# A change to a kernel

A Trainium2 kernel in Tile. Each change is traced through the code before it is run; then its result is given, and at the end why.

## The inputs

From the reference program:

~~~python
D_MODEL = 1024
BATCH = 1
SEQ = 512
DEPTH = 2
DEC_BATCH = 1
DEC_SEQ = 512
PAST_LEN = 128
GRID_W = 64
QBLK = 128
N_MEM = 256
EPS = 1e-6
ROPE_THETA = 10000.0
A_HEADS = 8
A_KV_HEADS = 2
A_GROUP = A_HEADS // A_KV_HEADS
A_DIM = 64
B_HEADS = 4
B_DIM = 64
B_VDIM = 2 * B_DIM
A_Q = A_HEADS * A_DIM
A_KV = A_KV_HEADS * A_DIM
B_QK = B_HEADS * 2 * B_DIM
B_V = B_HEADS * B_VDIM
EVEN_IN = A_Q + 2 * A_KV + 2 * B_QK + B_V
EVEN_MIX = A_HEADS * A_DIM + B_HEADS * B_VDIM
C_HEADS = 16
C_Q_RANK = 384
C_KV_RANK = 256
C_NOPE = 64
C_ROPE = 32
C_VDIM = 64
ODD_IN = C_Q_RANK + C_KV_RANK + C_ROPE
C_MIX = C_HEADS * C_VDIM
X_HEADS = 4
X_DIM = D_MODEL // X_HEADS
D_FF = ((-(-8 * D_MODEL // 3) + 255) // 256) * 256
N_EVEN = (DEPTH + 1) // 2
N_ODD = DEPTH // 2
kernel_name = 'hybrid_gqa_diff_mla_encoder'
~~~

The reference program's inputs, by name, type and shape:

~~~text
x_prompt: float32 [1, 512, 1024]
x_sample: float32 [1, 512, 1024]
mem_prompt: float32 [1, 256, 1024]
mem_sample: float32 [1, 256, 1024]
norm_mix: float32 [2, 1024]
e_w_in: float32 [1, 1024, 2304]
e_q_norm: float32 [1, 64]
e_k_norm: float32 [1, 64]
e_lam_q1: float32 [1, 64]
e_lam_k1: float32 [1, 64]
e_lam_q2: float32 [1, 64]
e_lam_k2: float32 [1, 64]
e_subln: float32 [1, 128]
e_w_out: float32 [1, 1024, 1024]
o_w_in: float32 [1, 1024, 672]
o_q_norm: float32 [1, 384]
o_kv_norm: float32 [1, 256]
o_w_uq: float32 [1, 384, 1536]
o_w_ukv: float32 [1, 256, 2048]
o_w_out: float32 [1, 1024, 1024]
norm_cross: float32 [2, 1024]
norm_mem: float32 [2, 1024]
w_cq: float32 [2, 1024, 1024]
w_ckv: float32 [2, 1024, 2048]
w_co: float32 [2, 1024, 1024]
norm_ffn: float32 [2, 1024]
w_gu: float32 [2, 1024, 5632]
w_down: float32 [2, 2816, 1024]
final_norm: float32 [1024]
~~~

## The kernel

This version passes the check below. Parts that the changes do not touch are left out, as marked.

~~~python
import math
from itertools import chain
from contextlib import ExitStack
import concourse.bass as bass
import concourse.tile as tile
from concourse import mybir
from concourse._compat import with_exitstack
F32 = mybir.dt.float32
F32R = mybir.dt.float32r
F16 = mybir.dt.float16
I32 = mybir.dt.int32
AF = mybir.ActivationFunctionType
ALU = mybir.AluOpType
AX = mybir.AxisListType
MUL, ADD, SUB = ALU.mult, ALU.add, ALU.subtract
D = 1024
T = 512
KC = 8
NMEM = 256
NFF = 22
EPS = 1e-6
LAM_INIT = 0.8 - 0.6 * math.exp(-0.3 * 0)
MLA_SCALE = 96.0 ** -0.5
SLOPES = [2.0 ** (-2 * (h + 1)) for h in range(4)]
G_MIX, G_CROSS, G_MEM, G_FFN, G_FIN, G_OQ, G_OKV, G_SUB, G_AE, G_AO, G_AK = (
    0, 16, 32, 48, 64, 72, 75, 77, 78, 79, 80)
N_G = 81
@with_exitstack
def trunk_kernel(ctx, tc, xt, memt, gains, lams, w_in0, w_out0, w_in1, w_uq, w_ukv, w_out1,
# ... lines 30 to 32 left out
    PSUM = bass.MemoryType.PSUM
    pool = lambda name, bufs, **k: ctx.enter_context(tc.tile_pool(name=name, bufs=bufs, **k))
# ... lines 35 to 48 left out
    def nm(s):
        uid[0] += 1
        return f"{s}{uid[0]}"
    def u_tile(grp, k, dt=F32R):
        return u2.tile([128, T], dt, tag=f"u{grp}{k // 4}", name=nm("u"))
    def f_tile():
        return f_p.tile([128, T], F32, tag="f", name=nm("f"))
    def psum(p, tag):
        return p.tile([128, T], F32, tag=tag, name=nm(tag))
    pg = lambda: psum(ps_g, "pg")
    pss = lambda: psum(ps_s, "pss")
    pt_ = lambda: psum(ps_t, "pt")
    pa = lambda: psum(ps_a, "pa")
    def raw(ap):
        return ap.bitcast(F32)
    def dram(shape):
        return dr.tile(shape, F32, tag=nm("d"), name=nm("dram"))
    dma = nc.sync.dma_start
    ident = cn.tile([128, 128], F32, name="ident")
    gn = cn.tile([128, N_G], F32, name="gn")
    nc.scalar.dma_start(gn, gains)
    blk = cn.tile([128, 8], F32, name="blk")
    cols = cn.tile([128, 8], F32, name="cols")
# ... lines 72 to 74 left out
    def split(hi, lo, f, eng=None):
        nc.scalar.copy(hi, f)
        (eng or nc.vector).tensor_tensor(out=lo, in0=f, in1=raw(hi), op=SUB)
    def load_w(src, n=1024, first=False):
        r = wr_p.tile([128, 1024], F32, tag="wr", name=nm("wr"))
        h = wh_p.tile([128, 1024], F32R, tag="wh", name=nm("wh"))
        l = wl_p.tile([128, 1024], F32R, tag="wl", name=nm("wl"))
        step = 256 if first else n
        for c in range(0, n, step):
            cs = slice(c, c + step)
            dma(r[:, cs], src[:, cs])
            nc.scalar.copy(h[:, cs], r[:, cs])
            (nc.vector if first else nc.gpsimd).tensor_tensor(out=l[:, cs], in0=r[:, cs],
                                                              in1=raw(h[:, cs]), op=SUB)
        return lambda i, n=1: (h[:, i * 128:(i + n) * 128], l[:, i * 128:(i + n) * 128])
    def gemm(ps, ws, xs):
        n = len(ws)
        for i, ((wh, wl), (xh, xl)) in enumerate(zip(ws, xs)):
            nc.tensor.matmul(ps, lhsT=wh, rhs=xh, start=(i == 0), stop=False)
            nc.tensor.matmul(ps, lhsT=wh, rhs=xl, start=False, stop=False)
            nc.tensor.matmul(ps, lhsT=wl, rhs=xh, start=False, stop=(i == n - 1))
    def newton(ps, n, inv, who=""):
        v = sm.tile([128, 4 if who else 32], F32, tag="v" + who, name=nm("v"), bufs=1)[:, :n]
        y = sm.tile([128, 4 if who else 32], F32, tag="y" + who, name=nm("y"), bufs=1)[:, :n]
        z = sm.tile([128, 4 if who else 32], F32, tag="z" + who, name=nm("z"), bufs=1)[:, :n]
# ... lines 100 to 110 left out
    def rstd(*args, **kw):
        return rstd_begin(*args, **kw)()
    def rstd_begin(ssq, dim, tmp=None, px=pa, who="", fac=None, inv=None, cols=None):
# ... lines 114 to 127 left out
        def end():
            p2 = px()
            for t in range(4):
                ts = slice(t * 128, (t + 1) * 128)
                nc.tensor.transpose(p2[:, ts], e[:, ts], ident)
            r = r_p.tile([128, T], F32, tag="r" + who, name=nm("r"), bufs=1 if who else 4)
            nc.scalar.copy(r, p2)
            return r
        return end
    def rstd_both(ssqs, dim, e):
# ... lines 138 to 147 left out
        for b in range(2):
# ... lines 149 to 152 left out
            r = r_p.tile([128, T], F32, tag="r", name=nm("r"), bufs=4)
# ... lines 154 to 175 left out
    class Stats:
        def __init__(self):
            self.t = None
        def add(self, f, eng=None, sq=None):
            first = self.t is None
            if first:
                self.t = r_p.tile([128, T], F32, tag="ssq", name=nm("ssq"), bufs=2)
            q = self.t if first else f_tile()
            if sq:
                sq.tensor_tensor(out=q, in0=f, in1=f, op=MUL)
            else:
                nc.scalar.activation(q, f, AF.Square)
            if not first:
                self.last = (eng or nc.gpsimd).tensor_tensor(out=self.t, in0=self.t, in1=q, op=ADD)
    def gsplit(f, g, grp, k):
        hi, lo = u_tile(grp, k), u_tile(grp, k)
        nc.scalar.activation(hi, f, AF.Copy, scale=gn[:, g:g + 1])
        nc.vector.scalar_tensor_tensor(out=lo, in0=f, scalar=gn[:, g:g + 1], in1=raw(hi), op0=MUL,
                                       op1=SUB)
        return hi, lo
    def run(gen):
        for _ in gen:
            pass
    def woven(main, fill, ratio):
        due = 0.0
        for c in main:
            yield c
            due += c * ratio
            while due > 0:
                got = next(fill, None)
                if got is None:
                    break
                yield got
                due -= got
    def weave(main, fill, ratio):
        run(woven(main, fill, ratio))
    def until(fill, done):
        while not done():
            next(fill)
    res = [[xt[m][:, b * T:(b + 1) * T] for m in range(KC)] for b in range(2)]
    xs = [[None] * KC, [None] * KC]
    R = [None, None]
    def load_x(at, g, ws):
        st = [Stats(), Stats()]
        for m in range(KC):
            if m == 1:
                ws.append(load_w(w_in0[1], first=True))
            for b in range(2):
                f = u_tile("B", m, F32)
                dma(f, res[b][m])
                if (b, m) == (0, 0):
                    ws.append(load_w(w_in0[0], first=True))
                if (b, m) == (1, 2):
                    dma(ident, ident_d)
                    dma(blk, blk_d)
                xs[b][m] = gsplit(f, g + m, "AC"[b], m)
                st[b].add(f, nc.vector if b else None, nc.gpsimd if b else None)
        R[:] = rstd_both([x.t for x in st], D,
                         at.tile([128, 2 * T], F32, tag="pt", name=nm("e"), bufs=4))
    def spill(b, m, f):
        d = dram([128, T])
        dma(d, f)
        res[b][m] = d
    def new_x(b, m, f, g, st, grp):
        spill(b, m, f)
        st.add(f)
        xs[b][m] = gsplit(f, g + m, grp, m)
    def proj_residual(b, wsrc, os_, put, ms=range(KC)):
        st = Stats()
        for m in ms:
            w = load_w(wsrc[m])
            rt = f_p.tile([128, T], F32, tag="res", name=nm("res"), bufs=1)
            dma(rt, res[b][m])
            p = pg()
            gemm(p, [w(k) for k in range(KC)], os_)
            f = f_tile()
            nc.vector.tensor_tensor(out=f, in0=p, in1=rt, op=ADD)
            put(m, f, st)
            yield 5.2
        R[b] = st
    def next_x(b, g, grp):
        return lambda m, f, st: new_x(b, m, f, g, st, grp)
    rms = [None, None]
    def settle(b, px, fac=None, begin=False):
        if isinstance(R[b], Stats):
            inv = None
            if fac is None:
                inv = rms[b] = sm.tile([128, 4], F32, tag="rms", name=nm("rms"), bufs=2)
            R[b] = rstd_begin(R[b].t, D, px=px, fac=fac, inv=inv)
        if callable(R[b]) and not begin:
            R[b] = R[b]()
    kd = [[None] * KC, [None] * KC]
    vd = [[[None] * 2 for _ in range(4)] for _ in range(2)]
    Rm = [None]
    def mem_norm():
        st = Stats()
        for m in range(KC):
            f = f_tile()
            dma(f, memt[m])
            st.add(f)
            yield
        Rm[0] = rstd_begin(st.t, D, px=pg, cols=mr)
        yield
        Rm[0] = Rm[0]()
# ... lines 280 to 324 left out
    def token_major(hi, lo, f):
        p = pg()
        for t in range(4):
            nc.tensor.transpose(p[:, t * 128:(t + 1) * 128], f[:, t * 128:(t + 1) * 128], ident)
        nc.scalar.copy(hi, p)
        nc.vector.tensor_tensor(out=lo, in0=p, in1=raw(hi), op=SUB)
    def token_major_pair(v0, v1, f, p):
        for t in range(4):
            nc.tensor.transpose(p[:, t * 128:(t + 1) * 128], f[:, t * 128:(t + 1) * 128], ident)
        pv = p.rearrange("p (k v e) -> p k v e", k=4, v=2)
        for v, x in enumerate((v0, v1)):
            xv = x.rearrange("p (k s e) -> p k s e", k=4, s=2)
            nc.scalar.copy(xv[:, :, 0], pv[:, :, v])
            nc.vector.tensor_tensor(out=xv[:, :, 1], in0=pv[:, :, v], in1=raw(xv[:, :, 0]), op=SUB)
    def new_o(of, grp, os_):
        k = len(os_)
        hi, lo = u_tile(grp, k), u_tile(grp, k)
        split(hi, lo, of, nc.gpsimd)
        os_.append((hi, lo))
    def softmax(at, s, n, dist=None, slope=1.0, early=False):
        mn = sm.tile([128, 1], F32, tag="mx", name=nm("mx"))
        su = sm.tile([128, 1], F32, tag="su", name=nm("su"))
        rs = sm.tile([128, 1], F32, tag="rs", name=nm("rs"))
        p = at.tile([128, T], F32, tag="p", name=nm("p"), bufs=3)[:, :n]
# ... lines 349 to 358 left out
    def scale_p(p, rs):
        nc.gpsimd.tensor_scalar(out=p, in0=p, scalar1=rs, scalar2=1.0, op0=MUL, op1=MUL)
    def transpose_p(p, nk, ph, pl):
        t = pt_()
        for k in range(nk):
            nc.tensor.transpose(t[:, k * 128:(k + 1) * 128], p[:, k * 128:(k + 1) * 128], ident)
        tv = t[:, :nk * 128].rearrange("p (k q) -> p k q", k=nk)
        nc.scalar.copy(ph, tv)
        nc.vector.tensor_tensor(out=pl, in0=tv, in1=raw(ph), op=SUB)
    def pt_tiles(at):
        return [at.tile([128, 1024], F32R, tag="pt", name=nm("ptt"), bufs=4) for _ in range(2)]
    def qtile(at):
        return at.tile([128, T], F32R, tag="q", name=nm("q"), bufs=nq[0])
    def ktile(at):
        x = at.tile([128, 2 * T], F32R, tag="kk", name=nm("kk"), bufs=2)
        return x, x[:, :T], x[:, T:]
    nq, nv = [3], [3]
    def vtile(at):
        return at.tile([128, T], F32R, tag="vt", name=nm("vt"), bufs=nv[0])
    def twice(rows, n):
        return rows.unsqueeze(1).broadcast_to([rows.shape[0], 2, n])
    def av64(half, pv, pth, ptl, v):
        o = pv[:, half * 256:(half + 1) * 256]
        for k in range(4):
            vk = v[:, k * 128:(k + 1) * 128]
            nc.tensor.matmul(o, lhsT=vk, rhs=pth[:, k * 256:(k + 1) * 256], start=(k == 0),
                             stop=False)
            nc.tensor.matmul(o, lhsT=vk, rhs=ptl[:, k * 256:(k + 1) * 256], start=False,
                             stop=(k == 3))
    def attend64(at, score, v, of, row, early=False):
        pv = pa()
        for half in range(2):
            pth, ptl = pt_tiles(at)
            for j in range(2):
                t = half * 2 + j
                s = pss()
                score(s, t)
                p, rs = softmax(at, s, T, early=early)
                scale_p(p, rs)
                view = lambda x: x.rearrange("p (k q) -> p k q", k=4)[:, :, j * 128:(j + 1) * 128]
                transpose_p(p, 4, view(pth), view(ptl))
                yield 1.4
            av64(half, pv, pth, ptl, v)
        sh = f_p.tile([128, T], F32, tag="sh", name=nm("sh"), bufs=1)[0:64]
        nc.scalar.copy(sh, pv[64:128])
        nc.vector.tensor_tensor(out=of[row:row + 64], in0=pv[0:64], in1=sh, op=ADD)
    sqA = [[dram([128, 2, 2, T]) for _ in range(2)] for _ in range(2)]
    skA = [dram([64, 2, 2, T]) for _ in range(2)]
    svA = [dram([2, 128, T]) for _ in range(2)]
    sqB = [[dram([128, 2, T]) for _ in range(4)] for _ in range(2)]
    skB = [[dram([128, 2, T]) for _ in range(4)] for _ in range(2)]
    svB = [[dram([2, 128, T]) for _ in range(4)] for _ in range(2)]
    def hl2(at):
        x = at.tile([128, 2 * T], F32R, tag="hl", name=nm("hl"), bufs=2)
        return x, x[:, :T], x[:, T:]
    def tt(eng, out, a, b, op):
        eng.tensor_tensor(out=out, in0=a, in1=b, op=op)
    def in_proj_even(at, first_w):
        cs = at.tile([128, 2 * T], F32, tag="kk", name="ropeA", bufs=2)
        cos, sin = cs[:, :T], cs[:, T:]
        def tmp():
            return at.tile([128, T], F32, tag="p", name=nm("tmp"), bufs=3)
        def hl_():
            return [at.tile([128, T], F32R, tag="vt", name=nm("hl"), bufs=3) for _ in range(2)]
        def tmp2():
            return at.tile([128, T], F32, tag="q", name=nm("tmp"), bufs=nq[0])
        def big():
            return at.tile([128, 1024], F32, tag="pt", name=nm("e"), bufs=4)
        def chunk(m, b, w):
            p = pss() if m == 1 else pg()
            gemm(p, [w(k) for k in range(KC)], xs[b])
            return p
        def rot(a, b_, neg):
            x, y = tmp(), tmp()
            tt(nc.gpsimd, x, a, cos, MUL)
            tt(nc.gpsimd, y, b_, sin, MUL)
            tt(nc.vector, x, x, y, SUB if neg else ADD)
            return x
# ... lines 437 to 476 left out
        for g in range(2):
            eob = []
            for i in range(2):
                w = load_w(w_in0[2 + 2 * g + i])
                e = at.tile([128, 1024], F32, tag="pt", name=nm("eo"), bufs=4)
# ... lines 482 to 494 left out
            for b in range(2):
# ... lines 496 to 499 left out
                for i in range(2):
# ... lines 501 to 505 left out
                    dma(sqA[b][g][:, i, 1], raw(lo))
    def in_proj_diff(at, done):
        def chunk(m, b, w):
            p = pt_() if m == 6 and b else pg()
            gemm(p, [w(k) for k in range(KC)], xs[b])
            return p
# ... lines 512 to 535 left out
    def make_lambda():
        l = f_tile()[:, :256].rearrange("p (i e) -> p i e", i=4)
        dma(l, lams.partition_broadcast(128))
        z = f_tile()[:, :128].rearrange("p (i e) -> p i e", i=2)
        for i in range(2):
            tt(nc.vector, z[:, i], l[:, 2 * i], l[:, 2 * i + 1], MUL)
        s = cn.tile([128, 2], F32, name="lams")
        nc.vector.tensor_reduce(out=s, in_=z, axis=AX.X, op=ADD)
        nc.scalar.activation(s, s, AF.Exp)
        tt(nc.vector, neglam_c, s[:, 1:2], s[:, 0:1], SUB)
        nc.vector.tensor_scalar(out=neglam_c, in0=neglam_c, scalar1=LAM_INIT, scalar2=None, op0=SUB)
        neglam[0] = neglam_c
    nc.vector.tensor_scalar(out=gsub, in0=gn[:, G_SUB:G_SUB + 1], scalar1=1.0 - LAM_INIT,
                            scalar2=None, op0=MUL)
    def attn_gqa(at, b, os_, grp):
        for kv in range(2):
# ... lines 552 to 554 left out
            for pair in range(2):
                of = f_p.tile([128, T], F32, tag="of", name=nm("of"), bufs=1)
# ... lines 557 to 559 left out
                    def score(s, t):
                        lh = q[:, t * 128:(t + 1) * 128]
                        nc.tensor.matmul(s, lhsT=lh, rhs=khh, start=True, stop=False)
                        nc.tensor.matmul(s, lhsT=lh, rhs=kll, start=False, stop=True)
                    yield from attend64(at, score, v, of, 64 * i)
                new_o(of, grp, os_)
    def attn_diff(at, b, tab, h, os_, grp):
        if True:
            vh, vl = vtile(at), vtile(at)
            dma(raw(vh), svB[b][h][0])
            dma(raw(vl), svB[b][h][1])
            st = []
            for c in range(2):
                q, (kk, khh, kll), r0 = qtile(at), ktile(at), 64 * c
                dma(raw(q), sqB[b][h][r0:r0 + 64].rearrange("d s n -> (d s) n"))
                dma(raw(kk), twice(skB[b][h][r0:r0 + 64].rearrange("d s n -> d (s n)"), 2 * T))
                st.append((q, khh, kll))
            pv = pa()
            for half in range(2):
                pth, ptl = pt_tiles(at)
                for j in range(2):
                    t = half * 2 + j
                    pr = []
                    for c in range(2):
                        q, khh, kll = st[c]
                        s = pss()
                        lh = q[:, t * 128:(t + 1) * 128]
                        nc.tensor.matmul(s, lhsT=lh, rhs=khh, start=True, stop=False)
                        nc.tensor.matmul(s, lhsT=lh, rhs=kll, start=False, stop=True)
                        c0 = 384 - 128 * t
                        pr.append(softmax(at, s, T, tab[:, c0:c0 + T], SLOPES[h]))
                    (p0, r0), (p1, r1) = pr
                    scale_p(p0, r0)
                    nc.vector.tensor_scalar(out=r1, in0=r1, scalar1=neglam[0], scalar2=None,
                                            op0=MUL)
                    nc.vector.scalar_tensor_tensor(out=p0, in0=p1, scalar=r1, in1=p0, op0=MUL,
                                                   op1=ADD)
                    view = lambda x: x.rearrange("p (k q) -> p k q", k=4)[:, :, j * 128:
                                                                          (j + 1) * 128]
                    transpose_p(p0, 4, view(pth), view(ptl))
                    yield 2.4
                o = pv[:, half * 256:(half + 1) * 256]
                for k in range(4):
                    gemm_k(o, vh[:, k * 128:(k + 1) * 128], vl[:, k * 128:(k + 1) * 128],
                           pth[:, k * 256:(k + 1) * 256], ptl[:, k * 256:(k + 1) * 256], k == 0,
                           k == 3)
            of = f_p.tile([128, T], F32, tag="of", name=nm("of"), bufs=1)
            nc.scalar.copy(of, pv)
            tmp = lambda: at.tile([128, T], F32, tag="p", name=nm("q"), bufs=3)
            q = tmp()
            nc.scalar.activation(q, of, AF.Square)
            r = rstd(q, 128, tmp, who="a")
            nc.vector.scalar_tensor_tensor(out=of, in0=of, scalar=gsub, in1=r, op0=MUL, op1=MUL)
            new_o(of, grp, os_)
    def gemm_k(o, wh, wl, xh, xl, first, last, **k):
        nc.tensor.matmul(o, lhsT=wh, rhs=xh, start=first, stop=False, **k)
        nc.tensor.matmul(o, lhsT=wh, rhs=xl, start=False, stop=False, **k)
        nc.tensor.matmul(o, lhsT=wl, rhs=xh, start=False, stop=last, **k)
# ... lines 618 to 622 left out
    def mla_in(at):
        cs = at.tile([128, 2 * T], F32, tag="kk", name="ropeK", bufs=2)
# ... lines 625 to 646 left out
        def c_tile(m):
            if m < 3:
                return at.tile([128, 2 * T], F32, tag="pt", name=nm("c"), bufs=4)
            return at.tile([128, T], F32, tag="q", name=nm("c"), bufs=nq[0])
        for lo_m, hi_m, gb, dim in ((0, 3, G_OQ, 384), (3, 5, G_OKV, 256)):
# ... lines 652 to 665 left out
            rs = rstd_both([x.t for x in st], dim,
                           at.tile([128, 2 * T], F32, tag="pt", name=nm("e"), bufs=4))
            for b in range(2):
                r = rs[b]
                for i, f in enumerate(c[b]):
# ... lines 671 to 675 left out
                    hi, lo = u_tile(g_, k_), u_tile(g_, k_)
                    split(hi, lo, f, nc.gpsimd if lo_m and b else None)
                    c_hl[b][lo_m + i] = (hi, lo)
        return c_hl
    def mla_up(at, c_hl, done):
        def qn(w, i, j):
            for b in range(2):
                p = pg()
                gemm(p, [w(i * 3 + k) for k in range(3)], c_hl[b][0:3])
                hl, hi, lo = hl2(at)
                nc.scalar.activation(hi, p, AF.Copy, scale=MLA_SCALE)
                nc.vector.scalar_tensor_tensor(out=lo, in0=p, scalar=MLA_SCALE, in1=raw(hi),
                                               op0=MUL, op1=SUB)
                dma(sqn[b][j], raw(hl))
                yield 1.95
        def keys(w, i, j):
            for b in range(2):
                p = pg()
                gemm(p, [w(i * 2 + k) for k in range(2)], c_hl[b][3:5])
                hl, hi, lo = hl2(at)
                split(hi, lo, p)
                dma(skn[b][j], raw(hl))
                yield 1.4
        def values(w, u):
            wv = [w(4 + 2 * k, 2) for k in range(2)]
            for b in range(2):
                for tp in range(2):
# ... lines 703 to 707 left out
                            gemm_k(p[:, j * 256:(j + 1) * 256], xh, xl, *wv[k], k == 0, k == 1)
                    for j in range(2):
                        t = tp * 2 + j
                        x = at.tile([128, 2 * T], F32R, tag="hl", name=nm("hl"), bufs=2)[:, :T]
                        xv = x.rearrange("p (h s e) -> p h s e", h=4, s=2)
                        pv = p[:, j * 256:(j + 1) * 256].rearrange("p (h e) -> p h e", h=4)
                        nc.scalar.copy(xv[:, :, 0], pv)
                        nc.vector.tensor_tensor(out=xv[:, :, 1], in0=pv, in1=raw(xv[:, :, 0]),
                                                op=SUB)
# ... lines 717 to 719 left out
        def rope_q(g):
            w = load_w(w_uq[4 + g][:, :768], 768)
            cs = at.tile([128, 2 * T], F32, tag="kk", name=nm("ropeC"), bufs=2)
            cos, sin = cs[:, :T], cs[:, T:]
            dma(cos, rope_c[0])
            dma(sin, rope_c[1])
            for b in range(2):
# ... lines 727 to 731 left out
                for i in range(2):
                    x, y = f_tile(), f_tile()
                    tt(nc.vector, x, eo[i], cos, MUL)
                    tt(nc.vector, y, eo[1 - i], sin, MUL)
                    tt(nc.gpsimd, x, x, y, SUB if i == 0 else ADD)
                    hl, hi, lo = hl2(at)
                    split(hi, lo, x)
                    dma(sqr[b][g][:, i], raw(hl))
                yield 3.9
        for u in range(4):
            j = 2 * u
            w = load_w(w_uq[j // 2][:, :768], 768)
            for i in range(2):
                yield from qn(w, i, j + i)
            if u % 2 == 0:
                yield from rope_q(u // 2)
            w = load_w(w_ukv[j // 2])
            for i in range(2):
                yield from keys(w, i, j + i)
            yield from values(w, u)
            done.append(u)
    def mla_kr(at, b):
        kr = at.tile([128, T], F32R, tag="kr", name=nm("kr"), bufs=1)
        dma(raw(kr), skr[b].rearrange("p i s k n -> (p i s k) n"))
        return kr
    def mla_attn(at, b, kr, js, os_, grp):
        for j in js:
            of = f_p.tile([128, T], F32, tag="of", name=nm("of"), bufs=1)
            for i in range(2):
                h = 2 * j + i
                q, (kk, khh, kll), qr, v, r0 = qtile(at), ktile(at), qtile(at), vtile(at), 64 * i
                dma(raw(q), sqn[b][j][r0:r0 + 64].rearrange("d s n -> (d s) n"))
                dma(raw(kk), twice(skn[b][j][r0:r0 + 64].rearrange("d s n -> d (s n)"), 2 * T))
                r0 = 16 * (h % 8)
                dma(raw(qr), twice(sqr[b][h // 8][r0:r0 + 16].rearrange("p i s n -> (p i s) n"), T))
                dma(raw(v), svn[b][h // 4][h % 4])
                def score(s, t):
                    ts = slice(t * 128, (t + 1) * 128)
                    nc.tensor.matmul(s, lhsT=q[:, ts], rhs=khh, start=True, stop=False)
                    nc.tensor.matmul(s, lhsT=q[:, ts], rhs=kll, start=False, stop=False)
                    nc.tensor.matmul(s, lhsT=qr[:, ts], rhs=kr, start=False, stop=True)
                yield from attend64(at, score, v, of, 64 * i, True)
            new_o(of, grp, os_)
    def cross_q(at, l, b, h, qs):
        ps = []
        for i in range(2):
            w = load_w(w_cq[l, 2 * h + i])
            p = pg()
            gemm(p, [w(k) for k in range(KC)], xs[b])
            ps.append(p)
            settle(b, pa if b else pg, begin=(i == 0))
            if h > 0 or i == 1:
                for p in ps:
                    f = f_tile()
                    nc.vector.scalar_tensor_tensor(out=f, in0=p, scalar=1.0 / 16, in1=R[b],
                                                   op0=MUL, op1=MUL)
                    _, hi, lo = hl2(at)
                    split(hi, lo, f)
                    qs.append((hi, lo))
                ps = []
            yield 5.2
    def cross(at, l, b, os_, grp, tail):
        qs = []
        yield from cross_q(at, l, b, 0, qs)
        for h in range(4):
            nxt = []
            fill = cross_q(at, l, b, h + 1, nxt) if h < 3 else tail
            yield from woven(cross_attn(at, l, b, h, qs, os_, grp), fill, 1.0 if h < 3 else 2.0)
            yield from fill
            qs = nxt
    def cross_attn(at, l, b, h, qs, os_, grp):
        if True:
# ... lines 804 to 810 left out
            for tp in range(2):
# ... lines 812 to 821 left out
                for j in range(2):
                    t = tp * 2 + j
                    p, rs = softmax(at, s[:, j * 256:(j + 1) * 256], 256, early=True)
                    scale_p(p, rs)
                    view = lambda x: x.rearrange("p (k q) -> p k q", k=2)[:, :, t * 128:
                                                                          (t + 1) * 128]
                    transpose_p(p, 2, view(pth), view(ptl))
                yield 2.0
            for i in range(2):
# ... lines 831 to 835 left out
                of = f_p.tile([128, T], F32, tag="of", name=nm("of"), bufs=1)
                nc.vector.tensor_copy(of, pv)
                new_o(of, grp, os_)
                yield 2.6
    def after_mixing(at, l, w_out, o, first, x_ops):
        oc = [[], []]
        x, y = ("A", "C") if l == 0 else ("C", "A")
        run(first)
        run(cross(at, l, 0, oc[0], "B",
                  proj_residual(1, w_out, o[1], next_x(1, G_CROSS + 8 * l, x))))
        run(cross(at, l, 1, oc[1], y, proj_residual(0, w_co[l], oc[0], x_ops.put0)))
        return oc[1]
    def lhs_ops(gw, src0, src1, n, add, sub, want=(1, 2, 3, 4, 5, 6, 7)):
        r0 = wr_p.tile([128, 1024], F32, tag="wr", name=nm("wr"))[:, :2 * n]
        dma(r0, src0)
        if want != (1, 2):
            r1 = wr_p.tile([128, 1024], F32, tag="wr", name=nm("wr"))[:, :2 * n]
            dma(r1, src1)
        ops = {}
        a, c = slice(0, n), slice(n, 2 * n)
        if 1 in want:
            h0 = wh_p.tile([128, 1024], F32R, tag="wh", name=nm("wh"))[:, :2 * n]
            l0 = wl_p.tile([128, 1024], F32R, tag="wl", name=nm("wl"))[:, :2 * n]
            split(h0, l0, r0, sub)
            ops[1], ops[2] = (h0[:, a], l0[:, a]), (h0[:, c], l0[:, c])
        def half(i, x, tag):
            if i in want:
                h, lo = [gw.tile([128, T], F32R, tag=tag + t, name=nm(tag))[:, :n] for t in "hl"]
                split(h, lo, x, sub)
                ops[i] = h, lo
        def comb(x, y, op):
            z = gw.tile([128, T], F32, tag="ws", name=nm("ws"), bufs=3)[:, :n]
            tt(add, z, x, y, op)
            return z
        if want == (1, 2):
            return ops
        s1 = comb(r1[:, a], r1[:, c], ADD)
        half(5, s1, "s1")
        s2 = comb(s1, r0[:, a], SUB)
        half(6, s2, "s2")
        if 3 in want:
            half(3, comb(r0[:, c], s2, SUB), "s4")
        if 7 in want:
            half(7, comb(r0[:, a], r1[:, a], SUB), "s3")
        half(4, r1[:, c], "a22")
        return ops
    def product(i, A, B, ps, first):
        n = len(B[i])
        for k in range(n):
            wh, wl = (x[:, k * 128:(k + 1) * 128] for x in A[i])
            gemm_k(ps, wh, wl, *B[i][k], first and k == 0, k == n - 1, skip_group_check=True)
        return ps
    CHAIN = {1: 0, 6: 0, 7: 0, 4: 0, 5: 1, 3: 1, 2: 2}
    class Banks:
        def __init__(self, A, B, tags=(pg, pss, pt_)):
            self.A, self.B, self.ps, self.tags = A, B, [None] * 3, tags
        def __call__(self, i):
            j = CHAIN[i]
            first = self.ps[j] is None
            if first:
                self.ps[j] = self.tags[j]()
            return product(i, self.A, self.B, self.ps[j], first)
    class XOps:
        def __init__(self, l):
            self.l, self.Rc, self.x0 = l, [None, None], [None] * KC
            self.B = {i: [None] * 4 for i in range(1, 8)}
            self.x, self.y = ("A", "C") if l == 0 else ("C", "A")
        def gain(self, out, b, m, f):
            if self.Rc[b] is None:
                self.Rc[b] = R[b]
            g = G_FFN + 8 * self.l + m
            nc.vector.scalar_tensor_tensor(out=out, in0=f, scalar=gn[:, g:g + 1], in1=self.Rc[b],
                                           op0=MUL, op1=MUL)
        def put0(self, m, f, st):
            spill(0, m, f)
            st.add(f)
            hi, lo = u_tile(self.x, m), u_tile(self.x, m)
            xg = f_tile()
            self.gain(xg, 0, m, f)
            self.x0[m] = dram([128, T])
            dma(self.x0[m], xg)
            split(hi, lo, xg)
            self.B[1 + m // 4][m % 4] = (hi, lo)
        def put1(self, gp):
            def put(m, f, st):
                spill(1, m, f)
                st.add(f)
                k = m % 4
                if k < 3:
                    xg = gp.tile([128, T], F32, tag="c", name=nm("xg"), bufs=5)
                else:
                    xg = f_p.tile([128, T], F32, tag="of" if m < 4 else "sh", name=nm("xg"), bufs=1)
                self.gain(xg, 1, m, f)
                def operand(i, f):
                    if i == 3:
                        hl = u_tile("B", 4), u_tile("B", 4)
                    elif k == 1:
                        hl = [gp.tile([128, T], F32R, tag="x", name=nm("x"), bufs=8)
                              for _ in range(2)]
                    else:
                        grp, half = {0: ("B", 0), 2: (self.y, 0), 3: (self.y, 4)}[k]
                        hl = u_tile(grp, half), u_tile(grp, half)
                    split(*hl, f, nc.gpsimd if k > 1 and i in (4, 7) else None)
                    self.B[i][k] = hl
                stage = lambda: gp.tile([128, T], F32, tag="ws", name=nm("xs"), bufs=3)
                x0 = gp.tile([128, T], F32, tag=("s1", "s2", "s4", "s3")[k] + "hl"[m // 4],
                             name=nm("x0"))
                dma(x0, self.x0[m])
                if m < 4:
                    t1 = stage()
                    tt(nc.vector, t1, xg, x0, SUB)
                    operand(5, t1)
                    self.keep = xg, t1
                    return
                (x12, t1), x22 = self.keep, xg
                operand(3, x22)
                t2 = stage()
                tt(nc.vector, t2, x22, t1, SUB)
                operand(6, t2)
                t3 = stage()
                tt(nc.gpsimd, t3, x22, x12, SUB)
                operand(7, t3)
                t4 = stage()
                tt(nc.gpsimd, t4, x0, t2, SUB)
                operand(4, t4)
            return put
    def ffn(l, oc, ops, g_next):
        x, y = ops.x, ops.y
        hd = {i: [dram([128, T]) for _ in range(NFF // 2)] for i in range(1, 8)}
        with tc.tile_pool(name=f"gp{l}", bufs=1) as gp:
            proj = proj_residual(1, w_co[l], oc, ops.put1(gp), (0, 4, 1, 5, 2, 6, 3, 7))
            next(proj)
            settle(0, pa, rms[0], begin=True)
            next(proj)
            settle(0, pa, rms[0])
            early = []
            for i, _ in enumerate(proj):
                if i == 3:
                    early.append(batch0_first(l, gp, ops.B, 0))
            early.append(batch0_first(l, gp, ops.B, 1))
            gate_up(l, gp, ops.B, hd, early)
            down(l, gp, x, y, hd, g_next)
    def batch0_first(l, gp, B, c):
        P = Banks(lhs_ops(gp, w_gu[l, 2 * c], None, 512, None, nc.vector, (1, 2)), B, (pss, pg, pt_))
        p1 = f_tile()
        nc.scalar.copy(p1, P(1))
        g0 = r_p.tile([128, T], F32, tag="ra", name=nm("g0"), bufs=1) if c == 0 else f_tile()
        tt(nc.vector, g0, P(2), p1, ADD)
        return P, g0
    def gate_up(l, gp, B, hd, early):
        ctile = lambda: gp.tile([128, T], F32, tag="c", name=nm("c"), bufs=5)
        for c in range(NFF):
            A = lhs_ops(gp, w_gu[l, 2 * c], w_gu[l, 2 * c + 1], 512, nc.gpsimd if c else nc.vector, nc.vector,
                        (5, 6, 3, 7, 4) if c < 2 else (1, 2, 5, 6, 3, 7, 4))
            up = [f_tile(), f_tile()]
            P, S, g = Banks(A, B), {}, [None, None]
            if c < 2:
                P, g[0] = early[c]
                P.A = A
            def keep(i):
                S[i] = ctile()
                nc.scalar.copy(S[i], P(i))
            def c11():
                g[0] = ctile()
                tt(nc.vector, g[0], P(2), S[1], ADD)
            def c12():
                tt(nc.vector, S[6], P(3), S[6], ADD)
                g[1] = S[6]
            def c21():
                tt(nc.vector, up[0], P(4), R[0], MUL)
            if c >= 2:
                keep(1)
                c11()
            if c:
                keep(6)
                keep(5)
                keep(7)
                c12()
            else:
                keep(5)
                settle(1, pa, rms[1], begin=True)
                keep(6)
                c12()
                settle(1, pa, rms[1])
                keep(7)
            c21()
            tt(nc.gpsimd, up[1], S[7], S[5], ADD)
            tt(nc.gpsimd, up[1], up[1], R[1], MUL)
            for b in range(2):
                tt(nc.vector, g[b], g[b], R[b], MUL)
                nc.scalar.activation(g[b], g[b], AF.Silu)
                tt(nc.gpsimd, up[b], up[b], g[b], MUL)
            j = c // 2
            tmp = lambda t: f_p.tile([128, T], F32, tag=t, name=nm("t"), bufs=1)
            if c % 2 == 0:
                b11, b12 = up
                t1 = tmp("of")
                tt(nc.vector, t1, b12, b11, SUB)
                dma(hd[1][j], b11)
                dma(hd[5][j], t1)
            else:
                b21, b22 = up
                t2, t4 = tmp("sh"), tmp("res")
                tt(nc.vector, t2, b22, t1, SUB)
                tt(nc.vector, b12, b22, b12, SUB)
                tt(nc.vector, t4, b21, t2, SUB)
                for i, f in ((2, b21), (3, b22), (6, t2), (7, b12), (4, t4)):
                    dma(hd[i][j], f)
    def down(l, gp, x, y, hd, g_next):
        st = [Stats(), Stats()]
        tile_ = lambda p, t, n: [p.tile([128, T], F32, tag=t, name=nm("acc"), bufs=k)
                                 for k in (n,) * min(n, 7)]
        spare = tile_(r_p, "ra", 1) + tile_(r_p, "r", 4)[:2] + tile_(f_p, "f", 5)[:1]
        spare += tile_(gp, "c", 5) + tile_(gp, "x", 8)
        acc = [spare[4 * q:4 * q + 4] for q in range(4)]
        into = {1: 0, 2: 0, 6: 1, 3: 1, 4: 2, 7: 3, 5: 3}
        rows = lambda q: ((0, q), (1, q), (0, q + 4), (1, q + 4))
        for gi, c0 in enumerate((0, 4, 10, 16)):
            hk = 3 if gi else 2
            order = (1, 2, 6, 5, 7, 3, 4) if gi else (1, 2, 5, 6, 3, 7, 4)
            last = gi == 3
            if last and g_next is None:
                order = (1, 2, 6, 7, 4, 5, 3)
            home = {1: (x, 0), 2: (x, 4), 3: (y, 0)}
            home.update({5: (y, 4), 6: ("B", 0), 7: ("B", 4)} if gi else
                        {5: (x, 0), 6: (x, 4), 7: ("B", 4), 4: (y, 4)})
            B = {i: [None] * hk for i in range(1, 8)}
            def two(i, j):
                g_, k_ = home[i] if i in home else [(x, 0), (x, 4), (y, 0)][j]
                B[i][j] = (u_tile(g_, k_), u_tile(g_, k_))
            for i in order:
                for j in range(hk):
                    two(i, j)
                    hi, lo = B[i][j]
                    load = dma(raw(lo), hd[i][c0 // 2 + j])
                    if i == 3:
                        loaded = load.ins
                    nc.scalar.copy(hi, raw(lo))
                    tt(nc.gpsimd if i in (7, 4) and gi else nc.vector, lo, raw(lo), raw(hi), SUB)
            if last and g_next is None:
                return down_last(l, gp, B, acc, into, rows, st)
            for q in range(4):
                n = hk * 128
                with tc.issue_after(loaded) if gi == 0 and q == 1 else ExitStack():
                    A = lhs_ops(gp, w_down[l, gi, q, :, :2 * n], w_down[l, gi, q + 4, :, :2 * n],
                                n, nc.vector, nc.gpsimd)
                a = acc[q]
                if gi == 0:
                    for f, (b, m) in zip(a, rows(q)):
                        dma(f, res[b][m])
                P = Banks(A, B)
                for i in order:
                    f = a[into[i]]
                    tt(nc.vector, f, P(i), f, ADD)
                if not last:
                    continue
                for f, (b, m) in zip(a, rows(q)):
                    new_x(b, m, f, g_next, st[b], "AB"[b])
        for b in range(2):
            R[b] = rstd(st[b].t, D)
    def down_last(l, gp, B, acc, into, rows, st):
        src = lambda q: (w_down[l, 3, q, :, :768], w_down[l, 3, q + 4, :, :768], 384)
        def final(b, outs):
            for m, o in outs:
                if m in (2, 5):
                    tt(nc.gpsimd, o, o, R[b], MUL)
                    nc.scalar.mul(o, o, gn[:, G_FIN + m:G_FIN + m + 1])
                else:
                    nc.vector.scalar_tensor_tensor(out=o, in0=o, in1=R[b],
                                                   scalar=gn[:, G_FIN + m:G_FIN + m + 1],
                                                   op0=MUL, op1=MUL)
                dma(yt[b, m], o)
        outs = [[], []]
        def sums(q, A, b, order):
            P = Banks(A, B)
            for i in order:
                f = acc[q][into[i]]
                tt(nc.vector, f, P(i), f, ADD)
            for f, (b_, m) in zip(acc[q], rows(q)):
                if b_ == b:
                    st[b].add(f, nc.vector if q == 3 else None)
                    outs[b].append((m, f))
        first = lambda q, A: sums(q, A, 0, (1, 2, 6, 7, 4))
        second = lambda q, A: sums(q, A, 1, (5, 3))
        ops = lambda q, *want: lhs_ops(gp, *src(q), nc.vector, nc.gpsimd, *want)
        for q in range(3):
            A = ops(q)
# ... lines 1123 to 1135 left out
    with ExitStack() as es:
        at = es.enter_context(tc.tile_pool(name="at0", bufs=4))
        warm = at.tile([128, T], F16, tag="p", name="warm", bufs=3)
# ... lines 1139 to 1145 left out
        tab = at.tile([128, 896], F16, tag="tab", name="tab", bufs=1)
        dma(tab, alibi_d)
        done = []
        diff = chain(in_proj_diff(at, done), cross_kv(0, at), cross_kv(1, at))
        weave(in_proj_even(at, first_w), diff, 0.5)
        o = [[], []]
        weave(attn_gqa(at, 0, o[0], "B"), diff, 1.1)
        for h in range(4):
            until(diff, lambda: h in done)
            weave(attn_diff(at, 0, tab, h, o[0], "B"), diff, 1.3)
        weave(attn_gqa(at, 1, o[1], "C"), diff, 1.5)
        for h in range(4):
            weave(attn_diff(at, 1, tab, h, o[1], "C"), diff, 1.5)
        run(diff)
        ops = XOps(0)
        oc = after_mixing(at, 0, w_out0, o, proj_residual(0, w_out0, o[0], next_x(0, G_CROSS, "A")), ops)
    ffn(0, oc, ops, G_MIX + 8)
    with ExitStack() as es:
        at = es.enter_context(tc.tile_pool(name="at1", bufs=4))
        nq[0], nv[0] = 4, 2
        c_hl = mla_in(at)
        done = []
        up = mla_up(at, c_hl, done)
        o = [[], []]
        until(up, lambda: 0 in done)
        kr = mla_kr(at, 0)
        for u in range(4):
            until(up, lambda: u in done)
            weave(mla_attn(at, 0, kr, range(2 * u, 2 * u + 2), o[0], "B"), up, 1.0)
        first = proj_residual(0, w_out1, o[0], next_x(0, G_CROSS + 8, "C"))
        weave(mla_attn(at, 1, mla_kr(at, 1), range(8), o[1], "A"), first, 0.30)
        ops = XOps(1)
        oc = after_mixing(at, 1, w_out1, o, first, ops)
    ffn(1, oc, ops, None)
def _tiles(w):
    import numpy as np
    k, n = w.shape
    return np.ascontiguousarray(
        w.reshape(k // 128, 128, n // 128, 128).transpose(2, 1, 0, 3)).reshape(n // 128, 128, k)
def _arrays(inp):
# ... lines 1186 to 1190 left out
    def col(v):
        return v.reshape(-1, 128).T
    gq, gk = a["e_q_norm"][0], a["e_k_norm"][0]
    gains = np.concatenate([
# ... lines 1195 to 1197 left out
        col(a["o_kv_norm"][0]), col(a["e_subln"][0]), col(np.tile(gq[0::2], 4)),
        col(np.tile(gq[1::2], 4)), col(np.concatenate([gk[0::2]] * 2 + [gk[1::2]] * 2))], axis=1)
# ... lines 1200 to 1227 left out
    gu = np.stack([_tiles(a["w_gu"][l]) for l in range(2)])
    w_gu = gu.reshape(2, 2, 22, 128, 1024).transpose(0, 2, 1, 3, 4).reshape(2, 44, 128, 1024)
# ... lines 1230 to 1236 left out
    def per_layer(x):
        return np.stack([_tiles(x[l]) for l in range(2)])
# ... lines 1239 to 1241 left out
    def freqs(n):
        return (10000.0 ** (-np.arange(n, dtype=f) / f(n))).astype(f)
# ... lines 1244 to 1247 left out
    rope_a = np.stack([np.tile(fn(ang).T, (4, 1)) for fn in (np.cos, np.sin)]).astype(f)
    ang = pos.astype(f)[:, None] * freqs(16)
    c, s = np.cos(ang).T.astype(f), np.sin(ang).T.astype(f)
    rope_c = np.stack([np.tile(c, (8, 1)), np.tile(s, (8, 1))]) * f(MLA_SCALE)
    rope_k = np.stack([np.tile(c, (4, 1)), np.concatenate([-s, s, -s, s])])
# ... lines 1253 to 1261 left out
        w_cq=per_layer(a["w_cq"]), w_ckv=w_ckv, w_co=per_layer(a["w_co"]),
        w_gu=w_gu, w_down=w_down, ident=np.eye(128, dtype=f), blk=blk, rope_a=rope_a,
        rope_c=rope_c, rope_k=rope_k, alibi=alibi)
    return {k: np.ascontiguousarray(v) for k, v in got.items()}
def kernel(**inputs):
# ... lines 1267 to 1273 left out
    for name, v in _arrays(inputs).items():
        arrays[f"in_{name}_dram"] = v
        args.append(nc.dram_tensor(f"in_{name}_dram", v.shape, _mybir.dt.from_np(v.dtype),
                                   kind="ExternalInput").ap())
    args.append(nc.dram_tensor("out_0_dram", (2, 8, 128, 512), _mybir.dt.float32,
# ... lines 1279 to 1285 left out
~~~

## The check

Each version is built for the chip and then run in the instruction-level simulator with its race detector on. The run must end, and the outputs must be finite and agree with the reference within bounds. A version can fail by a data race, a semaphore race, a deadlock, NaN or inf, wrong values, a read of memory that it has not written, or a refusal by the build. The simulator fills memory that was never written with NaN and refuses most reads of bytes that still belong to an earlier tile. Tile gives a tile its slot at its first write; tiles of one tag take their slots in the order in which the code first writes them, while other ready work may be reordered; a deadlock over slots is found when the kernel is built.

## Change 1, to the kernel above

~~~diff
--- before.py
+++ after.py
@@ -75,10 +75,16 @@
     def split(hi, lo, f, eng=None):
         nc.scalar.copy(hi, f)
         (eng or nc.vector).tensor_tensor(out=lo, in0=f, in1=raw(hi), op=SUB)
-    def load_w(src, n=1024, first=False):
+    los = {}
+    def load_w(src, n=1024, first=False, key=None):
         r = wr_p.tile([128, 1024], F32, tag="wr", name=nm("wr"))
         h = wh_p.tile([128, 1024], F32R, tag="wh", name=nm("wh"))
         l = wl_p.tile([128, 1024], F32R, tag="wl", name=nm("wl"))
+        if key in los:
+            dma(r, src)
+            dma(raw(l), los.pop(key))
+            nc.scalar.copy(h, r)
+            return lambda i, n=1: (h[:, i * 128:(i + n) * 128], l[:, i * 128:(i + n) * 128])
         step = 256 if first else n
         for c in range(0, n, step):
             cs = slice(c, c + step)
@@ -86,6 +92,9 @@
             nc.scalar.copy(h[:, cs], r[:, cs])
             (nc.vector if first else nc.gpsimd).tensor_tensor(out=l[:, cs], in0=r[:, cs],
                                                               in1=raw(h[:, cs]), op=SUB)
+        if key is not None:
+            los[key] = d = dram([128, 1024])
+            dma(d, raw(l))
         return lambda i, n=1: (h[:, i * 128:(i + n) * 128], l[:, i * 128:(i + n) * 128])
     def gemm(ps, ws, xs):
         n = len(ws)
@@ -240,10 +249,10 @@
         spill(b, m, f)
         st.add(f)
         xs[b][m] = gsplit(f, g + m, grp, m)
-    def proj_residual(b, wsrc, os_, put, ms=range(KC)):
+    def proj_residual(b, wsrc, name, os_, put, ms=range(KC)):
         st = Stats()
         for m in ms:
-            w = load_w(wsrc[m])
+            w = load_w(wsrc[m], key=(name, m))
             rt = f_p.tile([128, T], F32, tag="res", name=nm("res"), bufs=1)
             dma(rt, res[b][m])
             p = pg()
@@ -408,8 +417,8 @@
     sqB = [[dram([128, 2, T]) for _ in range(4)] for _ in range(2)]
     skB = [[dram([128, 2, T]) for _ in range(4)] for _ in range(2)]
     svB = [[dram([2, 128, T]) for _ in range(4)] for _ in range(2)]
-    def hl2(at):
-        x = at.tile([128, 2 * T], F32R, tag="hl", name=nm("hl"), bufs=2)
+    def hl2(at, tag="hl"):
+        x = at.tile([128, 2 * T], F32R, tag=tag, name=nm("hl"), bufs=4 if tag == "pt" else 2)
         return x, x[:, :T], x[:, T:]
     def tt(eng, out, a, b, op):
         eng.tensor_tensor(out=out, in0=a, in1=b, op=op)
@@ -678,11 +687,15 @@
                     c_hl[b][lo_m + i] = (hi, lo)
         return c_hl
     def mla_up(at, c_hl, done):
+        turn = [0]
+        def up_hl():
+            turn[0] += 1
+            return hl2(at, "pt" if not done and turn[0] % 3 else "hl")
         def qn(w, i, j):
             for b in range(2):
                 p = pg()
                 gemm(p, [w(i * 3 + k) for k in range(3)], c_hl[b][0:3])
-                hl, hi, lo = hl2(at)
+                hl, hi, lo = up_hl()
                 nc.scalar.activation(hi, p, AF.Copy, scale=MLA_SCALE)
                 nc.vector.scalar_tensor_tensor(out=lo, in0=p, scalar=MLA_SCALE, in1=raw(hi),
                                                op0=MUL, op1=SUB)
@@ -692,7 +705,7 @@
             for b in range(2):
                 p = pg()
                 gemm(p, [w(i * 2 + k) for k in range(2)], c_hl[b][3:5])
-                hl, hi, lo = hl2(at)
+                hl, hi, lo = up_hl()
                 split(hi, lo, p)
                 dma(skn[b][j], raw(hl))
                 yield 1.4
@@ -708,7 +721,7 @@
                             gemm_k(p[:, j * 256:(j + 1) * 256], xh, xl, *wv[k], k == 0, k == 1)
                     for j in range(2):
                         t = tp * 2 + j
-                        x = at.tile([128, 2 * T], F32R, tag="hl", name=nm("hl"), bufs=2)[:, :T]
+                        x = up_hl()[0][:, :T]
                         xv = x.rearrange("p (h s e) -> p h s e", h=4, s=2)
                         pv = p[:, j * 256:(j + 1) * 256].rearrange("p (h e) -> p h e", h=4)
                         nc.scalar.copy(xv[:, :, 0], pv)
@@ -734,7 +747,7 @@
                     tt(nc.vector, x, eo[i], cos, MUL)
                     tt(nc.vector, y, eo[1 - i], sin, MUL)
                     tt(nc.gpsimd, x, x, y, SUB if i == 0 else ADD)
-                    hl, hi, lo = hl2(at)
+                    hl, hi, lo = up_hl()
                     split(hi, lo, x)
                     dma(sqr[b][g][:, i], raw(hl))
                 yield 3.9
@@ -775,7 +788,7 @@
     def cross_q(at, l, b, h, qs):
         ps = []
         for i in range(2):
-            w = load_w(w_cq[l, 2 * h + i])
+            w = load_w(w_cq[l, 2 * h + i], key=("q", l, h, i))
             p = pg()
             gemm(p, [w(k) for k in range(KC)], xs[b])
             ps.append(p)
@@ -842,8 +855,8 @@
         x, y = ("A", "C") if l == 0 else ("C", "A")
         run(first)
         run(cross(at, l, 0, oc[0], "B",
-                  proj_residual(1, w_out, o[1], next_x(1, G_CROSS + 8 * l, x))))
-        run(cross(at, l, 1, oc[1], y, proj_residual(0, w_co[l], oc[0], x_ops.put0)))
+                  proj_residual(1, w_out, ("mix", l), o[1], next_x(1, G_CROSS + 8 * l, x))))
+        run(cross(at, l, 1, oc[1], y, proj_residual(0, w_co[l], ("co", l), oc[0], x_ops.put0)))
         return oc[1]
     def lhs_ops(gw, src0, src1, n, add, sub, want=(1, 2, 3, 4, 5, 6, 7)):
         r0 = wr_p.tile([128, 1024], F32, tag="wr", name=nm("wr"))[:, :2 * n]
@@ -938,7 +951,7 @@
                     split(*hl, f, nc.gpsimd if k > 1 and i in (4, 7) else None)
                     self.B[i][k] = hl
                 stage = lambda: gp.tile([128, T], F32, tag="ws", name=nm("xs"), bufs=3)
-                x0 = gp.tile([128, T], F32, tag=("s1", "s2", "s4", "s3")[k] + "hl"[m // 4],
+                x0 = gp.tile([128, T], F32, tag=("s4", "s3", "s4", "a22")[k] + "hl"[m // 4],
                              name=nm("x0"))
                 dma(x0, self.x0[m])
                 if m < 4:
@@ -963,7 +976,7 @@
         x, y = ops.x, ops.y
         hd = {i: [dram([128, T]) for _ in range(NFF // 2)] for i in range(1, 8)}
         with tc.tile_pool(name=f"gp{l}", bufs=1) as gp:
-            proj = proj_residual(1, w_co[l], oc, ops.put1(gp), (0, 4, 1, 5, 2, 6, 3, 7))
+            proj = proj_residual(1, w_co[l], ("co", l), oc, ops.put1(gp), (0, 4, 1, 5, 2, 6, 3, 7))
             next(proj)
             settle(0, pa, rms[0], begin=True)
             next(proj)
@@ -972,8 +985,10 @@
             for i, _ in enumerate(proj):
                 if i == 3:
                     early.append(batch0_first(l, gp, ops.B, 0))
+                if i == 4:
+                    rest = lhs_ops(gp, w_gu[l, 0], w_gu[l, 1], 512, nc.vector, nc.vector, (5, 6, 3, 7, 4))
             early.append(batch0_first(l, gp, ops.B, 1))
-            gate_up(l, gp, ops.B, hd, early)
+            gate_up(l, gp, ops.B, hd, early, rest)
             down(l, gp, x, y, hd, g_next)
     def batch0_first(l, gp, B, c):
         P = Banks(lhs_ops(gp, w_gu[l, 2 * c], None, 512, None, nc.vector, (1, 2)), B, (pss, pg, pt_))
@@ -982,11 +997,12 @@
         g0 = r_p.tile([128, T], F32, tag="ra", name=nm("g0"), bufs=1) if c == 0 else f_tile()
         tt(nc.vector, g0, P(2), p1, ADD)
         return P, g0
-    def gate_up(l, gp, B, hd, early):
+    def gate_up(l, gp, B, hd, early, rest):
         ctile = lambda: gp.tile([128, T], F32, tag="c", name=nm("c"), bufs=5)
         for c in range(NFF):
-            A = lhs_ops(gp, w_gu[l, 2 * c], w_gu[l, 2 * c + 1], 512, nc.gpsimd if c else nc.vector, nc.vector,
-                        (5, 6, 3, 7, 4) if c < 2 else (1, 2, 5, 6, 3, 7, 4))
+            A = rest if c == 0 else lhs_ops(
+                gp, w_gu[l, 2 * c], w_gu[l, 2 * c + 1], 512, nc.gpsimd, nc.vector,
+                (5, 6, 3, 7, 4) if c < 2 else (1, 2, 5, 6, 3, 7, 4))
             up = [f_tile(), f_tile()]
             P, S, g = Banks(A, B), {}, [None, None]
             if c < 2:
@@ -1158,7 +1174,7 @@
             weave(attn_diff(at, 1, tab, h, o[1], "C"), diff, 1.5)
         run(diff)
         ops = XOps(0)
-        oc = after_mixing(at, 0, w_out0, o, proj_residual(0, w_out0, o[0], next_x(0, G_CROSS, "A")), ops)
+        oc = after_mixing(at, 0, w_out0, o, proj_residual(0, w_out0, ("mix", 0), o[0], next_x(0, G_CROSS, "A")), ops)
     ffn(0, oc, ops, G_MIX + 8)
     with ExitStack() as es:
         at = es.enter_context(tc.tile_pool(name="at1", bufs=4))
@@ -1172,7 +1188,7 @@
         for u in range(4):
             until(up, lambda: u in done)
             weave(mla_attn(at, 0, kr, range(2 * u, 2 * u + 2), o[0], "B"), up, 1.0)
-        first = proj_residual(0, w_out1, o[0], next_x(0, G_CROSS + 8, "C"))
+        first = proj_residual(0, w_out1, ("mix", 1), o[0], next_x(0, G_CROSS + 8, "C"))
         weave(mla_attn(at, 1, mla_kr(at, 1), range(8), o[1], "A"), first, 0.30)
         ops = XOps(1)
         oc = after_mixing(at, 1, w_out1, o, first, ops)
~~~

### Trace

1. Hunks, in order.
- `load_w`: new dict `los` and argument `key`. A miss stores `l` in a DRAM tile; a hit loads `r` and `raw(l)` by DMA and copies `h`. Tags `wr`, `wh`, `wl`.
- `proj_residual`: new argument `name`, giving key `(name, m)`.
- `hl2`: new argument `tag`, with `bufs=4` for `"pt"`, otherwise 2.
- `mla_up`: `up_hl` alternates `pt` and `hl` tiles in `qn`, `keys`, `values` and `rope_q`.
- `cross_q`: key `("q", l, h, i)`.
- `after_mixing` and the main body: names `("mix", l)` and `("co", l)`.
- `put1`: the tags of `x0` become `("s4","s3","s4","a22")[k] + "hl"[m // 4]`, pool `gp`.
- `ffn`: at `i == 4` a new `rest = lhs_ops(..., (5, 6, 3, 7, 4))`, passed to `gate_up`.
- `gate_up`: `A = rest` at `c == 0`.

2. Keys of `load_w`. Does each hit find bytes written under its name from the same weight? `("mix", 0)` is written by `proj_residual(0, w_out0, ...)`, which `run(first)` exhausts before batch 1 uses the same name in the tail of `cross(at, l, 0, ...)`. `("co", l)` is written for m = 0..7 in the tail of `cross(at, l, 1, ...)`. It is then popped in `ffn` in the order 0, 4, 1, 5, 2, 6, 3, 7, and the key carries `m`, so the order does not matter. `("q", l, h, i)` is written for b = 0 and popped for b = 1, after the first `run(cross(...))` has ended. Unkeyed calls test `None in los`, which is false. Each key is made once and popped once; `dma(d, raw(l))` writes the whole [128, 1024], as n is 1024 in all keyed calls. This closes.

3. Operands on a hit. `dma(raw(l), los.pop(key))` is F32 to F32, so there is no cast; the Trainium skill ties casts during DMA to the GpSimd queue. The DRAM write and the later read go through a tile, so Tile derives the order and waits on the completion semaphore. The DRAM tag is unique per `nm("d")`. `raw(l)` holds values already written as F32R, and the read returns the same bits. This closes.

4. `up_hl`. A `pt` tile is [128, 1024] of 4 bytes, the size of the other `pt` tiles, also with `bufs=4`. Can it meet `pt_tiles` of attention? The tag is `pt` only while `not done`, and `until(up, lambda: 0 in done)` runs before the first `mla_attn`. Turns 1, 2 take `pt`, turn 3 takes `hl`, and so on. Each tile is written by ScalarE and VectorE, stored by one DMA, then released. The earlier holders, `c_tile` and the `e` of `mla_in`, have all their code accesses before `mla_up` starts. In `values`, `up_hl()[0][:, :T]` has the shape that the old line had. This closes.

5. Position of `rest`. `ms` is (0, 4, 1, 5, 2, 6, 3, 7). The two `next(proj)` calls run m = 0 and m = 4 up to their yields. The enumeration then gives i = 0 for m = 1, i = 1 for m = 5, i = 2 for m = 2, i = 3 for m = 6, i = 4 for m = 3, and i = 5 for m = 7. So `rest` is issued after `put` of m = 3 and before `put` of m = 7.

6. Tags of `x0` against `rest`. m = 0 takes `s4h`, 4 takes `s4l`, 1 takes `s3h`, 5 takes `s3l`, 2 takes `s4h`, 6 takes `s4l`, 3 takes `a22h`, 7 takes `a22l`. The pool is `tc.tile_pool(name=f"gp{l}", bufs=1)`, and neither `x0` nor `half` gives a `bufs`, so each of these tags has one slot. `rest` writes `s1h/l`, `s2h/l`, `s4h/l`, `s3h/l` and, by `half(4, r1[:, c], "a22")`, both `a22h` and `a22l`.

For the tiles of m = 0..6 and m = 3, does `rest` wait for something later? `x0` of m = 3 is read by `tt(nc.vector, t1, xg, x0, SUB)` inside its own `put`. `x0` of m = 6 in `s4l` is last read by `tt(nc.gpsimd, t4, x0, t2, SUB)`, in its own `put` too. All these readers precede `rest` in the code, so those slots free.

7. Does m = 7 get its `a22l`? Code order of first writes to `a22l`: `split(h, lo, x, sub)` of `rest` first, then `dma(x0, self.x0[m])` at m = 7. The second needs the only slot back from the first.
The readers of the `lo` part of `ops[4]` are the matmuls of `P(4)` in `gate_up` at c = 0, from `c21()`: `gemm_k(ps, wh, wl, *B[i][k], ...)` for k = 0..3. The tile is released only after the last of them, at k = 3.
That matmul reads `B[4][3]`. It is set in `put` at m = 7 by `operand(4, t4)`, with `t4` from `tt(nc.gpsimd, t4, x0, t2, SUB)`, which reads the very `x0` that waits for the slot.

8. Can another order break this cycle? The two writers of `a22l` keep their code order, and the slot holds one tile. `want` contains 4, so `half(4, ...)` does allocate. For `early[0]`, `gate_up` sets `P.A = A`, so `P(4)` reads its `A` operand from `rest`. The chain is: `x0`(7) waits for release of `lo`(4); release waits for the k = 3 matmul of product 4; that matmul waits for `t4`; `t4` waits for `x0`(7). In the earlier version the c = 0 `lhs_ops` ran in `gate_up`, after the whole of `proj`, so `x0` came first. The cycle exists already in layer 0's `ffn`.

9. The remaining place: tag `ws` with 3 slots. `t1` of m = 3 is kept in `self.keep` until m = 7, so `rest` has two free. `s1` is read by its `split` and the `s2` subtraction, which `s2` can receive; then `s1` frees for the next. A slot always comes back without m = 7, given a free pool. This does not add a second cycle.

10. Weighing. The key cache and the `pt` staging close on their own lines. Step 7 is a cycle over one slot that no schedule avoids, and it is met when slots are assigned, before any values exist. The forecast is that the build or the run stops in a deadlock over `a22l`.

Verdict before the run: it deadlocks (chance of passing: 4 in 100).

### Result

The version deadlocked.

~~~text
DeadlockException: Deadlock detected!
Tile acc3537_13567 (needed by I-13865, InstDMACopy from kernel.py::1101) is waiting for a slot of tag 'x' of pool 'gp0' (bufs=8); all of that tag's slots are held by x2768_9871, x2769_9872, x2784_9925, x2785_9926, x2787_9931, x2788_9932, x2790_9937, x2791_9938.
Tile acc3522_13552 (needed by I-13680, InstDMACopy from kernel.py::1101) is waiting for a slot of tag 'ra' of pool 'r' (bufs=1); all of that tag's slots are held by g02833_10078.
Tile x02875_10217 (needed by I-10218, InstDMACopy from kernel.py::956) is waiting for a slot of tag 'a22l' of pool 'gp0' (bufs=1); all of that tag's slots are held by a222864_10172.
Tile wr2933_10514 (needed by I-10515, InstDMACopy from kernel.py::866) is waiting for a slot of tag 'wr' of pool 'wr' (bufs=3); all of that tag's slots are held by wr2908_10391, wr2909_10393, wr2932_10512.
Tile a222922_10419 (needed by I-10421, InstTensorCopy from kernel.py::76) is waiting for a slot of tag 'a22h' of pool 'gp0' (bufs=1); all of that tag's slots are held by a222863_10171.
If the tiles on a line above must be live at the same time, raise bufs= for their tag or give some of them another tag.
  line 1296, in kernel: with _tile.TileContext(nc, schedule_with_timeline_sim=True) as tc:
~~~

## Trying a fix

Step 7 of the trace found this: `x02875_10217` waits for `a22l` of `gp0` (bufs=1), held by `a222864_10172` of `rest`. The `x`, `ra`, `wr` and `a22h` lines stand behind it. `x0` of m = 7 needs a slot outside `rest`; `res` is free once `rt` is added.

~~~diff
--- before.py
+++ after.py
@@ -952,6 +952,9 @@
                     self.B[i][k] = hl
                 stage = lambda: gp.tile([128, T], F32, tag="ws", name=nm("xs"), bufs=3)
-                x0 = gp.tile([128, T], F32, tag=("s4", "s3", "s4", "a22")[k] + "hl"[m // 4],
-                             name=nm("x0"))
+                if m == 7:
+                    x0 = f_p.tile([128, T], F32, tag="res", name=nm("x0"), bufs=1)
+                else:
+                    x0 = gp.tile([128, T], F32, tag=("s4", "s3", "s4", "a22")[k] + "hl"[m // 4],
+                                 name=nm("x0"))
                 dma(x0, self.x0[m])
                 if m < 4:
~~~

The `res` slot is last held by `rt` of m = 7, whose only reader makes `f`, ahead of `put`; the next writer is `t4` of `gate_up` at c = 1. So `x0` waits for nothing in `rest`, and `t4` in `put` completes operand 4. Shape and `bufs=1` match, and no space is added. The remaining risk is a second deadlock in `ws` or `wr`, or a fault in the key cache, hidden so far; the message shows neither, so passing is likely. Chance of passing: 88 in 100.

The patched version passed the check.

The run confirms that a slot outside `rest` removes the deadlock, with the whole hoist, the key cache and the `pt` staging kept; it does not prove those parts singly, and the patched version was not run on a chip. The patch cures the fault. It adds one wait: the load of the last `x0` must wait for the reader of `rt`. By the code order, issuing `rest` at `i == 5` would also remove this cycle, since `rest` would then come after `put` of m = 7; that variant was not run.

## Why change 1 failed

The rule that decides is that tiles of one tag are first written in code order (the check's text), and a single slot comes back only after its tile's last reader. Here the last reader of the early `a22l` tile needs `t4`, which reads the `x0` that waits for that slot. Before the change the `lhs_ops` call that makes operands 5, 6, 3, 7 and 4 for c = 0 stood in `gate_up`, after `proj` was exhausted, so every `x0` came in the code, with its readers, before any operand took its tag.

On a chip. The build stops while the instructions are being ordered, so no program exists and nothing reaches a chip.

The trace in hindsight. The forecast was right, and step 7 decided it. The pool in the message also confirms step 8's "layer 0's `ffn`". The order in step 5 and the tag list of step 6 recount correctly. Step 9's "given a free pool" leaves its closing conditional, yet the patched version passes with `ws` at 3 slots and all of `rest` still issued before `put` of m = 7. The patched version also keeps what steps 2 to 4 examine, the key cache and the `pt` staging, and it passes.

To carry over. When code that writes tiles is moved ahead of other code that writes the same tags, count the slots of each shared tag. If the later tile can get its slot only from an early tile, check whether the last use of that early tile depends on the later one.
